# A change to a kernel

A Trainium2 kernel in raw Bass. Each change is traced through the code before it is run; then its result is given, and at the end why.

## The inputs

From the reference program:

~~~python
D_MODEL = 1024
BATCH = 1
SEQ = 512
DEPTH = 2
F32 = jnp.float32
N_BRANCH = 4
ROPE_THETA = 500000.0
NORM_EPS = 1e-6
Q_BLOCK = 128
NEG_INF = -1e30
GDN_HEADS = 4
GDN_DK = 64
GDN_DV = 64
GDN_CONV = 4
GDN_CHUNK = 64
MLA_HEADS = 4
MLA_Q_LORA = 256
MLA_KV_LORA = 128
MLA_NOPE = 64
MLA_ROPE = 32
MLA_DV = 64
RWKV_HEADS = 4
RWKV_DH = 64
RWKV_DECAY_LORA = 64
RWKV_AAA_LORA = 64
RWKV_GATE_LORA = 128
RWKV_GN_EPS = 64e-5
DSA_HEADS = 4
DSA_DH = 64
IDX_HEADS = 8
IDX_DH = 64
IDX_TOPK_MAX = 256
D_FF = 4 * D_MODEL
GDN_QKV = 2 * GDN_HEADS * GDN_DK + GDN_HEADS * GDN_DV
GDN_SPLITS = (GDN_QKV, GDN_HEADS, GDN_HEADS, GDN_HEADS * GDN_DV)
MLA_SPLITS = (MLA_Q_LORA, MLA_KV_LORA, MLA_ROPE)
RWKV_W = RWKV_HEADS * RWKV_DH
RWKV_SPLITS = (RWKV_W, RWKV_W, RWKV_W, RWKV_DECAY_LORA, RWKV_AAA_LORA, RWKV_GATE_LORA)
DSA_W = DSA_HEADS * DSA_DH
DSA_SPLITS = (IDX_HEADS * IDX_DH, IDX_DH, IDX_HEADS, DSA_W, DSA_W, DSA_W)
GATE_SPLITS = (D_MODEL,) * N_BRANCH
~~~

The reference program's inputs, by name, type and shape:

~~~text
x: float32 [1, 512, 1024]
positions: int32 [1, 512]
mix_norm_g: float32 [2, 1024]
w_in: float32 [2, 1024, 7920]
gdn_conv_w: float32 [2, 4, 768]
gdn_a_log: float32 [2, 4]
gdn_dt_bias: float32 [2, 4]
gdn_norm_g: float32 [2, 64]
mla_q_norm_g: float32 [2, 256]
mla_kv_norm_g: float32 [2, 128]
mla_w_uq: float32 [2, 256, 384]
mla_w_ukv: float32 [2, 128, 512]
rwkv_mu: float32 [2, 1024]
rwkv_w0: float32 [2, 256]
rwkv_w_w2: float32 [2, 64, 256]
rwkv_a0: float32 [2, 256]
rwkv_w_a2: float32 [2, 64, 256]
rwkv_w_g2: float32 [2, 128, 256]
rwkv_k_k: float32 [2, 256]
rwkv_k_a: float32 [2, 256]
rwkv_r_k: float32 [2, 4, 64]
rwkv_ln_w: float32 [2, 256]
rwkv_ln_b: float32 [2, 256]
w_out_gdn: float32 [2, 256, 1024]
w_out_mla: float32 [2, 256, 1024]
w_out_rwkv: float32 [2, 256, 1024]
w_out_dsa: float32 [2, 256, 1024]
w_o: float32 [2, 1024, 1024]
mlp_norm_g: float32 [2, 1024]
w_up: float32 [2, 1024, 4096]
w_down: float32 [2, 4096, 1024]
final_norm_g: float32 [1024]
~~~

## The kernel

This version passes the check below. Parts that the changes do not touch are left out, as marked.

~~~python
from contextlib import ExitStack
import numpy as np
import concourse.bass as bass
from concourse import mybir
ALU = mybir.AluOpType
ACT = mybir.ActivationFunctionType
F32 = mybir.dt.float32
F32R = mybir.dt.float32r
I32 = mybir.dt.int32
AX_X = mybir.AxisListType.X
P = 128
T = 512
D = 1024
L = 2
KT = D // P
# ... lines 16 to 35 left out
SPLIT = 2
QUARTERS = 4
def unit_list():
    u = [("rw", i) for i in range(8)] + [("misc", i) for i in range(2)]
    u += [("gd", i) for i in range(8)]
    u += [("merge", 2, i) for i in range(8)]
    u += [("ds", i) for i in range(10)]
    u += [("merge", 0, i) for i in range(4)]
    u += [("cq", i) for i in range(2)]
    u += [("merge", 0, i) for i in range(4, 8)]
    u += [("merge", 3, i) for i in range(8)]
    u += [("merge", 1, i) for i in range(8)]
# ... lines 48 to 58 left out
def _constants():
# ... lines 60 to 71 left out
    parts.append(("first_c", half(-1.0 * level(1).T)))
    for s in LEVELS:
        parts.append((f"level{s}_c", half(level(s))))
# ... lines 75 to 80 left out
    parts.append(("causal", np.where(n[None, :] <= n[:, None], 0.0, NEG)))
# ... lines 82 to 105 left out
    at, cols = 0, []
    for name, a in parts:
# ... lines 108 to 110 left out
        cols.append(a)
# ... lines 112 to 122 left out
def build(nc, x_in, pos_in, wstream, par_in, const_in, tabs, x_dram, out):
    ctx = ExitStack()
    with ctx:
# ... lines 126 to 129 left out
        h_hi = sb("h_hi", [P, KT, T], F32R)
        h_lo = sb("h_lo", [P, KT, T], F32R)
        mg = sb("mg", [P, KT, T])
        ring = sb("ring", [P, RING, KT, P])
        out_ring = sb("out_ring", [P, OUT_RING, 2, P])
        w_hi = sb("w_hi", [P, SPLIT, KT, P], F32R)
        w_lo = sb("w_lo", [P, SPLIT, KT, P], F32R)
# ... lines 137 to 150 left out
        with nc.sbuf_tensor("arena", [P, AQ * T], F32) as arena:
            pass
        parts = sb("parts", [P, 4, KT, T], F32R)
        def ar(q, shape, at=0):
# ... lines 155 to 160 left out
        xT = ar(AQ - KT, (KT, T))
# ... lines 162 to 169 left out
        bank_f = [ctx.enter_context(nc.psum_tensor("bank_f", [P, T], F32))]
        S, per, before, key = {}, {}, {}, {}
# ... lines 172 to 181 left out
        a_full = sem("a_full")
        f_full = sem("f_full")
        v_full = sem("v_full")
# ... lines 185 to 199 left out
        for name, n in (
            ("split_hi", NU), ("split_lo", NU),
# ... lines 202 to 208 left out
            ("g_in", 6), ("g_z", 2), ("g_conv", 6), ("g_sig", 6), ("g_sq", 1), ("g_l2", 4),
# ... lines 210 to 215 left out
            ("d_in", 8), ("d_vf", 2), ("d_v", 2), ("d_ik", 2), ("d_rot", 8), ("d_sc", 24), ("d_acc", 24), ("d_bias", 4),
# ... lines 217 to 221 left out
            ("mg_sig", 32), ("mg_raw", 4), ("mg_done", 32), ("mg_hi", 8), ("mg_lo", 8), ("wo_done", 8), ("up_relu", 32), ("up_sq", 32), ("up_hi", 32), ("up_done", 32), ("g_zs", 1), ("r_s0", 1), ("g_s0", 1), ("down_done", 8 * QUARTERS),
        ):
            ev(name, n)
        def at(l, name, k):
            return l * per[key[name]] + before[name] + k
        class Banks:
# ... lines 228 to 232 left out
            def next(self, pool, done, value=None):
                i = self.used[pool] % len(self.pools[pool])
                self.used[pool] += 1
                sem_, emptied = self.reader[pool][i]
                if value is None:
                    self.counts[key[done]] = self.counts.get(key[done], 0) + 1
                    value = self.counts[key[done]]
                self.reader[pool][i] = (S[done], value)
                return self.pools[pool][i], sem_, emptied
# ... lines 242 to 244 left out
            def next(self):
                self.n += 1
                return self.n
            def bank(self):
                return self.banks[(self.n - 1) % len(self.banks)]
# ... lines 250 to 253 left out
        def merges_to(g):
            return sum(UNITS[i % NU][0] == "merge" for i in range(g))
        block = ctx.enter_context(nc.Block())
        R = dict(
            rw=ar(0, (4, T + 1)), rm=ar(9, (8, T)), sw=ar(5, (2, T)), cs=ar(7, (2, T)), a=ar(35, (2, T)), g=ar(29, (2, T)),
            p=ar(17, (2, T)), pi=ar(19, (2, T)), pe=ar(21, (2, T)), kk=ar(23, (2, T)), tmp=ar(25, (2, T)),
            rt=ar(27, (2, T)), et=ar(0, (2, T)), bd=ar(31, (2, T)), kd=ar(33, (2, T)),
            bh=ar(39, (2, T)), kh=ar(41, (2, T)), bon=ar(43, (2, T)),
            e_tok=ar(17, (TT, 256)), b_tok=ar(19, (TT, 256)), k_tok=ar(21, (TT, 256)), v_tokz=ar(23, (TT, 2, 256)),
# ... lines 263 to 266 left out
        G = dict(
            g_of=gsm[:, 4, :].unsqueeze(2).to_broadcast([P, M, C]),
            ci=mg[:, 0:6, :], zi=mg[:, 4:6, :], co=ar(31, (6, T)), z=ar(13, (2, T)), sig=ar(37, (6, T)), sq=ar(0, (4, T)), rs=ar(37, (4, T)),
# ... lines 270 to 277 left out
        Dv = dict(
            rl=ar(0, (2, T)), sc=ar(2, (T,)), wk=ar(3, (T,)), gt=ar(4, (T,)), eq=ar(5, (T,)), cum=ar(6, (T,)), bias=ar(7, (TT, T)),
            ss=ar(11, (4, T)), iq=ar(15, (4, T)), q=ar(19, (2, T)), k=ar(21, (2, T)), vf=ar(23, (2, T)), pt=ar(23, (2, TT, P)),
# ... lines 281 to 302 left out
        def _(sp):
# ... lines 304 to 309 left out
            for g in range(L * NU):
                l, u = divmod(g, NU)
                if g >= RING:
                    sp.wait_ge(S["split_lo"], g - RING + 1)
                sp.dma_start(ring[:, g % RING, :, :], wstream[g, :, 0:KT * P].rearrange("p (k n) -> p k n", n=P)).then_inc(w_here[g % RING], 16)
                if UNITS[u][0] == "merge":
                    n = merges_to(g)
                    if n >= OUT_RING:
                        sp.wait_ge(S["mg_done"], n - OUT_RING + 1)
                    sp.dma_start(out_ring[:, n % OUT_RING, :, :], wstream[g, :, KT * P:].rearrange("p (k n) -> p k n", n=P)).then_inc(out_here[n % OUT_RING], 16)
# ... lines 320 to 325 left out
                if UNITS[u] == ("merge", 1, 0):
# ... lines 327 to 335 left out
        def _(pool):
            pool.dma_start(par[:], par_in[0]).then_inc(par_here, 16)
            for g in range(L * NU):
                l, u = divmod(g, NU)
                pool.wait_ge(S["split_hi"], g + 1)
                for half in range(2):
                    ks = slice(4 * half, 4 * half + 4)
                    raw = ring[:, g % RING, ks, :]
                    ins = nc.gpsimd.tensor_tensor(w_lo[:, g % SPLIT, ks, :], raw, w_hi[:, g % SPLIT, ks, :].bitcast(F32), ALU.subtract)
                ins.then_inc(S["split_lo"], 1)
# ... lines 346 to 350 left out
                if UNITS[u] == ("ds", 0):
                    pool.wait_ge(tab_out, 64)
                    pool.wait_ge(S["g_u"], at(l, "g_u", 2))
                    pool.dma_start(Dv["tab"], tabs[0].rearrange("k p t -> p k t")).then_inc(tab_d_here, 16)
                if UNITS[u] == ("merge", 3, 2):
# ... lines 356 to 361 left out
        def _(pe):
            mm = nc.tensor.matmul
            banks = Banks()
            unit = [0]
            def begin_unit(want, l):
                g = unit[0]
                assert UNITS[g % NU] == want and g // NU == l, (UNITS[g % NU], want)
                unit[0] += 1
                pe.wait_ge(S["split_hi"], g + 1)
                return g
            def split_product(g, b, hi, lo, sem_name=None, k0=0):
                s = g % SPLIT
                for k in range(KT):
                    if sem_name:
                        pe.wait_ge(S[sem_name], k0 + k + 1)
                    mm(b[:], w_hi[:, s, k, :], hi[:, k, :], start=k == 0, stop=False)
                    mm(b[:], w_hi[:, s, k, :], lo[:, k, :], start=False, stop=False)
                pe.wait_ge(S["split_lo"], g + 1)
                for k in range(KT):
                    ins = mm(b[:], w_lo[:, s, k, :], hi[:, k, :], start=False, stop=k == KT - 1)
                return ins
            def feat_group(want, l, hi, lo, pool, done, sem_name=None, k0=0):
                g = begin_unit(want, l)
                b, reader, emptied = banks.next(pool, done)
                pe.wait_ge(reader, emptied)
                split_product(g, b, hi, lo, sem_name, k0).then_inc(a_full if pool == "a" else v_full, 1)
            def mean_square(l):
# ... lines 389 to 391 left out
                mm(b[:], cst("ones"), sums[1], start=True, stop=True).then_inc(v_full, 1)
            def token_root(l):
# ... lines 394 to 396 left out
                for t in range(TT):
                    ins = mm(b[:, t:t + 1], sums[0][:, t * P:(t + 1) * P], cst("ones")[:, 0:1], start=True, stop=True)
                ins.then_inc(v_full, 1)
                b, reader, emptied = banks.next("v", "n_g", at(l, "n_g", KT))
                pe.wait_ge(reader, emptied)
                pe.wait_ge(S["n_rs"], at(l, "n_rs", 1))
# ... lines 403 to 417 stand in the diff
                    pe.wait_ge(S[output], at(l, output, per[output]))
                merge_outputs(slot, numbers)
            def merge_outputs(slot, numbers):
                for j in range(2):
                    b, reader, emptied = banks.next("v", "mg_done")
                    pe.wait_ge(reader, emptied)
                    n = numbers[j]
                    pe.wait_ge(out_here[n % OUT_RING], 16 * (n // OUT_RING + 1))
# ... lines 426 to 431 stand in the diff
                    numbers.append(merges_to(g))
                    b, reader, emptied = banks.next("f", "mg_raw")
                    banks.counts["mg_sig"] += 1
                    pe.wait_ge(reader, emptied)
                    for k in range(KT):
                        mm(b[:], w_hi[:, g % SPLIT, k, :], h_hi[:, k, :], start=k == 0, stop=False)
                        mm(b[:], w_hi[:, g % SPLIT, k, :], h_lo[:, k, :], start=False, stop=False)
                        if k % 2 == 1:
                            yield
                    pe.wait_ge(S["split_lo"], g + 1)
                    for k in range(KT):
                        ins = mm(b[:], w_lo[:, g % SPLIT, k, :], h_hi[:, k, :], start=False, stop=k == KT - 1)
                        if k == 3:
                            yield
                    ins.then_inc(f_full, 1)
                    yield
# ... lines 448 to 458 left out
            def pair_matrices(lhs, rhs, x):
# ... lines 460 to 463 left out
                for k in range(TT * 2):
                    t, f = divmod(k, 2)
                    for p_ in range(2):
                        cols = quarter(2 * t + p_)
                        last0 = mm(b0[quarter(p_), k * C:(k + 1) * C], lhs[0:C, f, cols], rhs[0:C, f, cols], start=True, stop=True)
                        last1 = mm(b1[quarter(p_), k * C:(k + 1) * C], lhs[C:P, f, cols], rhs[C:P, f, cols], start=True, stop=True)
                last0.then_inc(v_full, 1)
                last1.then_inc(v_full, 1)
            def chunk_products(pool, done, half, lhs, rhs):
                b, reader, emptied = banks.next(pool, done)
                pe.wait_ge(reader, emptied)
                for k in range(M // 2):
                    m = half * M // 2 + k
                    for p_ in range(2):
                        ins = mm(b[quarter(p_), k * C:(k + 1) * C], lhs[quarter(p_), m, :], rhs(m, p_), start=True, stop=True)
# ... lines 479 to 499 left out
            def through(l, x, V, rhs):
# ... lines 501 to 505 left out
                for k in range(2 * TT):
                    f, t = divmod(k, TT)
                    for hp in range(2):
                        h = 2 * f + hp
                        last0 = mm(b0[quarter(hp), k * C:(k + 1) * C], V["e_tok"][0:C, t, quarter(h)], V["x"][0:C, t * H + h, :], start=True, stop=True)
                        last1 = mm(b1[quarter(hp), k * C:(k + 1) * C], V["e_tok"][C:P, t, quarter(h)], V["x"][C:P, t * H + h, :], start=True, stop=True)
# ... lines 512 to 515 left out
            def scan(l, x, V, fill):
                pe.wait_ge(S[x + "_s0"], at(l, x + "_s0", 1))
                pe.wait_ge(S[x + "_wt"], at(l, x + "_wt", 2))
                for c in range(NC):
                    t, par_ = divmod(c, 2)
                    rows = slice(par_ * C, (par_ + 1) * C)
                    if c:
                        pe.wait_ge(S[x + "_s"], at(l, x + "_s", c))
                    b, reader, emptied = banks.next("v", x + "_ws")
                    pe.wait_ge(reader, emptied)
                    for f in range(2):
                        ins = mm(b[rows, f * P:(f + 1) * P], V["wt"][:, f, c * C:(c + 1) * C],
                                 s_z[:, f, :, :], start=True, stop=True)
                    ins.then_inc(v_full, 1)
                    bo, reader, emptied = banks.next("a", x + "_o")
                    pe.wait_ge(reader, emptied)
                    bs, reader, emptied = banks.next("v", x + "_s")
                    pe.wait_ge(reader, emptied)
                    dst_o = [bo[h % 2 * C:(h % 2 + 1) * C, h // 2 * C:(h // 2 + 1) * C] for h in range(H)]
                    dst_s = [bs[h % 2 * C:(h % 2 + 1) * C, h // 2 * C:(h // 2 + 1) * C] for h in range(H)]
                    cols = [slice(h * C, (h + 1) * C) for h in range(H)]
                    for h in range(H):
                        mm(dst_o[h], s_z[:, h // 2, h % 2, :], V["rt"][:, h // 2, c * C:(c + 1) * C], start=h < 2, stop=False)
                        if "ark" in V:
                            mm(dst_o[h], V["v_tokz"][:, t, par_, cols[h]], V["ark"][:, t * H + h, :], start=False, stop=False)
                            mm(dst_s[h], V["k_tok"][:, t, cols[h]], V["v_tokz"][:, t, par_, cols[h]], start=h < 2, stop=False)
                    pe.wait_ge(S[x + "_ws"], at(l, x + "_ws", c + 1))
                    for h in range(H):
                        ins = mm(dst_s[h], V["b_tok"][:, t, cols[h]], un_z[:, par_, cols[h]],
                                 start="ark" not in V, stop="ark" not in V or h >= 2)
                    ins.then_inc(v_full, 1)
                    for h in range(H):
                        ins = mm(dst_o[h], un_z[:, par_, cols[h]], V["arb"][:, t * H + h, :], start=False, stop=h >= 2)
                    ins.then_inc(a_full, 1)
                    fill(c)
            def block_sums(l, need, k, src, tiles, done):
                pe.wait_ge(S[need], at(l, need, k))
                for i in range(tiles):
                    b, reader, emptied = banks.next("v", done)
                    pe.wait_ge(reader, emptied)
                    mm(b[:], cst("blocks"), src[:, i, :], start=True, stop=True).then_inc(v_full, 1)
            def attention(l, x, q_of, k_of, v, fill):
                steps = [(qt, h) for qt in range(TT) for h in range(H)]
                for i in range(len(steps) + 3):
                    if i < len(steps):
# ... lines 561 to 563 left out
                        mm(b[:, 0:(qt + 1) * P], q_of(h, qt), k_of(h, (qt + 1) * P), start=True, stop=True).then_inc(v_full, 1)
# ... lines 565 to 573 left out
                    if i >= 3:
# ... lines 575 to 580 left out
                        for k in range(qt + 1):
                            ins = mm(b[rows, 0:P], v[:, k, h * C:(h + 1) * C], V_pt(x)[:, j % 2, k, :],
# ... lines 583 to 585 left out
            def V_ss(x):
                return (Dv if x == "d" else Mv)["ss"]
            def V_pt(x):
                return (Dv if x == "d" else Mv)["pt"]
            pe.wait_ge(const_here, 16)
            for k in range(KT):
# ... lines 592 to 597 left out
            for l in range(L):
# ... lines 599 to 602 left out
                def project_rw(count):
                    for _ in range(count):
                        i = next(rw)
                        if i == 0:
                            feat_group(("rw", i), l, h_hi, h_lo, "a", "r_in", "n_h", at(l, "n_h", 0))
                        else:
                            feat_group(("rw", i), l, h_hi, h_lo, "a", "r_in")
                def low_rank(weights, act_tile):
                    for f in range(2):
                        b, reader, emptied = banks.next("a", "r_lora")
                        pe.wait_ge(reader, emptied)
                        mm(b[:], weights[:, f * P:(f + 1) * P], act_tile, start=True, stop=True).then_inc(a_full, 1)
# ... lines 615 to 623 left out
                for i in range(2):
                    feat_group(("misc", i), l, h_hi, h_lo, "a", "misc_in")
# ... lines 626 to 631 left out
                feat_group(("gd", 0), l, h_hi, h_lo, "a", "g_in")
                block_sums(l, "r_bsq", 2, R["tmp"], 2, "r_bon")
                for i in range(1, 6):
                    feat_group(("gd", i), l, h_hi, h_lo, "a", "g_in")
# ... lines 636 to 639 left out
                pair_matrices(R["kd"], R["rt"], "r")
                pair_matrices(R["bd"], R["rt"], "r")
                invert(l, "r", R, lambda n: None)
                pe.wait_ge(S["r_tok"], at(l, "r_tok", 8))
                for half in range(2):
# ... lines 645 to 657 stand in the diff
                merge_outputs(0, more)
                pe.wait_ge(S["g_g"], at(l, "g_g", 2))
                for src, rhs in (("g", "upto"), ("g", "after"), ("b", "ident")):
                    for f in range(2):
                        b, reader, emptied = banks.next("a", "g_feat")
                        pe.wait_ge(reader, emptied)
                        for t in range(TT):
                            m = t * H + 2 * f
                            wide = G["g_wide" if src == "g" else "b_wide"][:, m * C:(m + 2) * C]
                            ins = mm(b[:, t * P:(t + 1) * P], wide, cst(rhs), start=True, stop=True)
# ... lines 668 to 670 left out
                mm(b[:, 0:M], cst("upto"), gsm[:, 4, :], start=True, stop=True).then_inc(v_full, 1)
                for half in range(2):
                    chunk_products("v", "g_row", half, G["g_of"], lambda m, p_: cst("upto")[quarter(p_), quarter(p_)])
                merge(l, 2, 0, 2)
                merge(l, 2, 0, 3)
                pe.wait_ge(S["g_prep"], at(l, "g_prep", 1))
                transposes((G["et"], G["vb"], G["bh"]), "g")
                pair_matrices(G["co"][:, 2:4, :], G["kb"], "g")
                pair_matrices(G["co"][:, 2:4, :], G["co"][:, 0:2, :], "g")
# ... lines 680 to 700 stand in the diff
                            mm(b[:], cst(nm), misc[:, 1, :], start=True, stop=True).then_inc(v_full, 1)
                    if 2 <= i:
                        j = i - 2
                        src = Dv["iq"][:, j, :] if j < 4 else Dv["q"][:, j - 4, :] if j < 6 else Dv["k"][:, j - 6, :]
                        b, reader, emptied = banks.next("v", "d_rot")
                        pe.wait_ge(reader, emptied)
                        pe.wait_ge(S["d_in"], at(l, "d_in", j + 1))
                        mm(b[:], cst("rot_d"), src, start=True, stop=True).then_inc(v_full, 1)
                pe.wait_ge(S["d_vf"], at(l, "d_vf", 2))
                for half in range(2):
                    b, reader, emptied = banks.next("a", "d_v")
                    pe.wait_ge(reader, emptied)
                    for t2 in range(2):
                        for f in range(2):
                            t = 2 * half + t2
                            ins = nc.tensor.transpose(b[:, t2 * 256 + f * P:t2 * 256 + (f + 1) * P], Dv["vf"][:, f, t * P:(t + 1) * P], cst("ident"))
                    ins.then_inc(a_full, 1)
                for qt in range(1, TT):
                    if qt > 1:
                        index_scores(qt)
                    merge(l, 0, 1, qt - 1)
                    if qt == 2:
                        for i in range(2):
                            feat_group(("cq", i), l, h_hi, h_lo, "a", "m_in")
                merge(l, 0, 1, 3)
                numbers = []
                pieces = gate_pieces(l, 3, 0, numbers)
                pe.wait_ge(S["d_rot"], at(l, "d_rot", 8))
                pe.wait_ge(S["d_kz"], at(l, "d_kz", 2))
                attention(l, "d", lambda h, qt: Dv["q"][:, h // 2, qt * P:(qt + 1) * P],
                          lambda h, n: Dv["kz"][:, h // 2, h % 2, 0:n], Dv["v"], lambda i: next(pieces) if i in GATE_STEPS else None)
                more = gates(l, 3, 1)
                pe.wait_ge(S["d_o"], at(l, "d_o", 16))
                merge_outputs(0, numbers)
# ... lines 735 to 738 left out
                for k in range(2):
                    ins = mm(b[:], cst("ones"), Mv["sq"][:, k, :], start=k == 0, stop=k == 1)
# ... lines 741 to 743 left out
                mm(b[:], cst("ones"), Mv["sq"][:, 2, :], start=True, stop=True).then_inc(v_full, 1)
                merge(l, 3, 0, 2)
                pe.wait_ge(S["m_c"], at(l, "m_c", 1))
                for h in range(H):
                    b, reader, emptied = banks.next("a", "m_q")
                    pe.wait_ge(reader, emptied)
                    for k in range(2):
                        ins = mm(b[0:96, :], pr("uq")[:, k * 384 + h * 96:k * 384 + (h + 1) * 96], Mv["cq"][:, k, :], start=k == 0, stop=k == 1)
                    ins.then_inc(a_full, 1)
                for h in range(H):
                    b, reader, emptied = banks.next("a", "m_k")
                    pe.wait_ge(reader, emptied)
                    mm(b[0:64, :], pr("ukv")[:, h * P:h * P + C], misc[:, 0, :], start=True, stop=True).then_inc(a_full, 1)
                for half in range(2):
                    b, reader, emptied = banks.next("a", "m_v")
                    pe.wait_ge(reader, emptied)
                    for t2 in range(2):
                        t = 2 * half + t2
                        ins = mm(b[:, t2 * 256:(t2 + 1) * 256], misc[:, 0, t * P:(t + 1) * P],
# ... lines 763 to 766 left out
                mm(b[0:96, :], cst("rot_m")[64:96, 0:96], misc[64:96, 1, :], start=True, stop=True).then_inc(v_full, 1)
                for h in range(H):
# ... lines 769 to 771 left out
                    mm(b[0:96, :], cst("rot_m")[0:96, 0:96], Mv["q"][0:96, h, :], start=True, stop=True).then_inc(v_full, 1)
                merge(l, 3, 0, 3)
# ... lines 774 to 777 left out
                numbers = []
                pieces = gate_pieces(l, 1, 0, numbers)
                attention(l, "m", lambda h, qt: Mv["q"][0:96, h, qt * P:(qt + 1) * P],
                          lambda h, n: Mv["k"][0:96, h, 0:n], Mv["v"], lambda i: next(pieces) if i in GATE_STEPS else None)
                more = gates(l, 1, 1)
                pe.wait_ge(S["m_o"], at(l, "m_o", 16))
                merge_outputs(1, numbers)
                merge_outputs(1, more)
                for i in range(2, 4):
                    merge(l, 1, 1, i)
                for i in range(8):
                    if i == 0:
                        feat_group(("wo", i), l, mg_hi, mg_lo, "v", "wo_done", "mg_lo", at(l, "mg_lo", 0))
                    else:
                        feat_group(("wo", i), l, mg_hi, mg_lo, "v", "wo_done")
                for q in range(QUARTERS + 1):
                    if q < QUARTERS:
                        for i in range(8):
                            if q == 0 and i == 0:
                                feat_group(("up", i), l, h_hi, h_lo, "a", "up_relu", "n_h", at(l, "n_h", 8))
                                mean_square(l)
                            else:
                                feat_group(("up", 8 * q + i), l, h_hi, h_lo, "a", "up_relu")
                    if q >= 1:
                        for i in range(8):
                            hi, lo = up_hi[(q - 1) % 2], up_lo[(q - 1) % 2]
                            if i == 0:
                                feat_group(("down", q - 1, i), l, hi, lo, "v", "down_done", "up_done", at(l, "up_done", 8 * (q - 1)))
                            else:
                                feat_group(("down", q - 1, i), l, hi, lo, "v", "down_done")
# ... lines 808 to 818 left out
        def _(act):
            act_fn = nc.scalar.activation
            filled = Filled(bank_a)
            filled_f = Filled(bank_f)
            def bank_m(b):
                return b[:].rearrange("p (m n) -> p m n", n=C)
            def invert(l, x, V, fill):
                for half in range(2):
                    act.wait_ge(a_full, filled.next())
                    b = filled.bank()
                    act_fn(V["t"][:, half * M // 2:(half + 1) * M // 2, :], bank_m(b), ACT.Copy).then_inc(S[x + "_ti"], 1)
                for n in range(len(LEVELS)):
                    fill(n)
            def tok(l, x, V, names):
                for nm in names:
                    for half in range(2):
                        act.wait_ge(a_full, filled.next())
                        b = filled.bank()
                        if nm == "v_tokz":
                            for p in range(2):
                                rows = slice(p * C, (p + 1) * C)
                                last = act_fn(V[nm][rows, 2 * half:2 * half + 2, p, :],
                                              b[rows, :].rearrange("p (t n) -> p t n", n=256), ACT.Copy)
                        else:
                            last = act_fn(V[nm][:, 2 * half:2 * half + 2, :], b[:].rearrange("p (t n) -> p t n", n=256), ACT.Copy)
                        last.then_inc(S[x + "_tok"], 1)
            def after_inverse(l, x, V):
                for p_ in range(2):
# ... lines 847 to 849 left out
                    act_fn(wt[:, :, p_, :], bank_m(b), ACT.Copy).then_inc(S[x + "_wt"], 1)
                for half in range(2):
                    act.wait_ge(a_full, filled.next())
                    b = filled.bank()
                    act_fn(V["up"][:, 2 * half:2 * half + 2, :], b[:].rearrange("p (t n) -> p t n", n=256), ACT.Copy).then_inc(S[x + "_u"], 1)
            def outputs(l, x, V, fill):
                for c in range(NC):
                    act.wait_ge(a_full, filled.next())
                    b = filled.bank()
                    act_fn(V["o"][:, :, c * C:(c + 1) * C], b[:, 0:P].rearrange("p (f n) -> p f n", n=C), ACT.Copy).then_inc(S[x + "_o"], 1)
                    fill(c)
            sigs = [0]
            def merge_sig(l):
                for _ in range(2):
# ... lines 864 to 868 left out
                    act_fn(sg[:, n % 2, :], b[:], ACT.Sigmoid).then_inc(S["mg_sig"], 1)
                    sigs[0] += 1
                    split_next()
            def piecewise_sig(l, i):
                if i in (GATE_STEPS[5], GATE_STEPS[11]):
                    act.wait_ge(f_full, filled_f.next())
                    n = sigs[0] + (i == GATE_STEPS[11])
                    if n >= 2:
# ... lines 877 to 884 stand in the diff
                    sigs[0] += 1
            units = [0]
            def split_next():
                g = units[0]
                if g < L * NU:
                    act.wait_ge(w_here[g % RING], 16 * (g // RING + 1))
                    act_fn(w_hi[:, g % SPLIT, :, :], ring[:, g % RING, :, :],
                           ACT.Copy).then_inc(S["split_hi"], 1)
                    units[0] += 1
# ... lines 894 to 897 left out
            def norm_root(l, parts=True):
                act.wait_ge(S["n_rec"], at(l, "n_rec", 1))
                act_fn(root, root, ACT.Sqrt).then_inc(S["n_rs"], 1)
                if parts:
                    for k in range(KT):
                        act.wait_ge(S["n_g"], at(l, "n_g", k + 1))
                        act_fn(h_hi[:, k, :], mg[:, k, :], ACT.Copy).then_inc(S["n_hi"], 1)
            def attention(l, x, V, fill):
                steps = [(qt, h) for qt in range(TT) for h in range(H)]
                for i in range(len(steps) + 3):
# ... lines 908 to 912 left out
                    if 2 <= i < len(steps) + 2:
# ... lines 914 to 919 left out
                        act_fn(V["pt"][:, j % 2, 0:qt + 1, :], b[:, 0:(qt + 1) * P].rearrange("p (k n) -> p k n", n=P), ACT.Copy).then_inc(S[x + "_pt"], 1)
                    fill(i)
            split_next()
            split_next()
            for l in range(L):
                if l == 0:
                    for k in range(KT):
# ... lines 927 to 934 left out
                def take_rw(i):
# ... lines 936 to 939 left out
                    act_fn(R["rw"][:, i % 4, 1:T + 1], b[:], ACT.Copy).then_inc(S["r_in"], 1)
                    split_next()
                def take_low_rank(name, bias):
                    for f in range(2):
# ... lines 944 to 947 left out
                        else:
                            act_fn(R[name][:, f, :], b[:], ACT.Copy).then_inc(S["r_lora"], 1)
# ... lines 950 to 971 left out
                for i in range(2):
                    act.wait_ge(a_full, filled.next())
                    b = filled.bank()
                    act_fn(misc[:, i, :], b[:], ACT.Copy).then_inc(S["misc_in"], 1)
                    split_next()
                act.wait_ge(a_full, filled.next())
                b = filled.bank()
                act_fn(ab[:, :, :], b[:].rearrange("p (t n) -> p t n", n=P)[:, :, 96:112], ACT.Copy).then_inc(S["ab_in"], 1)
                for i in range(6):
                    act.wait_ge(a_full, filled.next())
                    b = filled.bank()
                    act_fn(G["ci"][:, i, :], b[:], ACT.Copy).then_inc(S["g_in"], 1)
                    split_next()
                act.wait_ge(S["r_feat"], at(l, "r_feat", 4))
                tok(l, "r", R, ("e_tok", "v_tokz", "b_tok", "k_tok"))
# ... lines 987 to 1001 stand in the diff
                act.wait_ge(S["r_gr"], at(l, "r_gr", 1))
                act_fn(R["sq"], R["sq"], ACT.Sqrt).then_inc(S["r_gs"], 1)
                merge_sig(l)
                merge_sig(l)
                act.wait_ge(S["g_t1"], at(l, "g_t1", 1))
# ... lines 1007 to 1010 left out
                for i in range(6):
# ... lines 1012 to 1015 left out
                    act_fn(dst, b[:], ACT.Exp if i < 4 else ACT.Copy).then_inc(S["g_feat"], 1)
# ... lines 1017 to 1019 left out
                    act_fn(G["d"][:, ms, :], G["d"][:, ms, :], ACT.Exp).then_inc(S["g_d"], 1)
                act.wait_ge(S["g_l2r"], at(l, "g_l2r", 1))
                act_fn(G["rs"], G["rs"], ACT.Sqrt).then_inc(S["g_l2s"], 1)
                merge_sig(l)
                merge_sig(l)
                act.wait_ge(S["g_prep"], at(l, "g_prep", 1))
# ... lines 1026 to 1032 stand in the diff
                        i = 8 * (qt - 1) + h
                        act.wait_ge(a_full, filled.next())
                        b = filled.bank()
# ... lines 1036 to 1045 stand in the diff
                    b = filled.bank()
                    dst = Dv["iq"][:, i, :] if i < 4 else Dv["q"][:, i - 4, :] if i < 6 else Dv["k"][:, i - 6, :]
                    act_fn(dst, b[:], ACT.Copy).then_inc(S["d_in"], 1)
                    split_next()
                for f in range(2):
                    act.wait_ge(a_full, filled.next())
                    b = filled.bank()
                    act_fn(Dv["vf"][:, f, :], b[:], ACT.Copy).then_inc(S["d_vf"], 1)
                    split_next()
                for half in range(2):
                    act.wait_ge(a_full, filled.next())
                    b = filled.bank()
                    act_fn(Dv["v"][:, 2 * half:2 * half + 2, :], b[:].rearrange("p (t n) -> p t n", n=256), ACT.Copy).then_inc(S["d_v"], 1)
                for qt in range(1, TT):
                    if qt > 1:
                        rectify(qt)
                    merge_sig(l)
                    if qt == 2:
                        for j in range(2):
                            act.wait_ge(a_full, filled.next())
                            b = filled.bank()
                            act_fn(Mv["cq"][:, j, :], b[:], ACT.Copy).then_inc(S["m_in"], 1)
# ... lines 1068 to 1074 stand in the diff
                merge_sig(l)
                for h in range(H):
                    act.wait_ge(a_full, filled.next())
                    b = filled.bank()
                    act_fn(Mv["q"][0:96, h, :], b[0:96, :], ACT.Copy).then_inc(S["m_q"], 1)
                for h in range(H):
                    act.wait_ge(a_full, filled.next())
                    b = filled.bank()
                    act_fn(Mv["k"][0:64, h, :], b[0:64, :], ACT.Copy).then_inc(S["m_k"], 1)
                for half in range(2):
                    act.wait_ge(a_full, filled.next())
                    b = filled.bank()
# ... lines 1087 to 1093 stand in the diff
                        merge_sig(l)
                    for m in range(mg_tile, mg_tile + 2):
                        act.wait_ge(S["mg_done"], at(l, "mg_done", 24 + m + 1))
                        act_fn(mg_hi[:, m, :], mg[:, m, :], ACT.Copy).then_inc(S["mg_hi"], 1)
                    mg_tile += 2
                act.wait_ge(x_back, 16 * (l + 1))
                for m in range(8):
                    act.wait_ge(S["wo_done"], at(l, "wo_done", m + 1))
                    act_fn(h_hi[:, m, :], xT[:, m, :], ACT.Copy, scale=pr("mlp_g", m)).then_inc(S["n_hi"], 1)
                    split_next()
                    square(l, 1, m)
                for q in range(QUARTERS + 1):
                    if q < QUARTERS:
                        for i in range(8):
# ... lines 1108 to 1115 left out
                            split_next()
                    if q >= 1:
                        for m in range(8):
# ... lines 1119 to 1121 left out
                            split_next()
            norm_root(L, False)
            for half in range(2):
                for t in range(TT):
                    act.wait_ge(a_full, filled.next())
                    b = filled.bank()
                    act_fn(xout[:, t, half * T:(half + 1) * T], b[:], ACT.Copy).then_inc(S["o_tok"], 1)
        @block.vector
        def _(dve):
# ... lines 1131 to 1154 left out
            def norm(l, gain, parts=True):
# ... lines 1156 to 1163 left out
                for k in range(KT + 1):
                    if k < KT:
                        ins = v.scalar_tensor_tensor(mg[:, k, :], xT[:, k, :], pr(gain, k), b[:], MUL, MUL)
                        ins.then_inc(S["n_g"], 1)
                    if parts and k >= 1:
                        dve.wait_ge(S["n_hi"], at(l, "n_hi", k))
                        v.tensor_tensor(h_lo[:, k - 1, :], mg[:, k - 1, :], h_hi[:, k - 1, :].bitcast(F32), SUB).then_inc(S["n_h"], 1)
            def low_part(l, k):
                dve.wait_ge(S["n_hi"], at(l, "n_hi", KT + k + 1))
                v.scalar_tensor_tensor(h_lo[:, k, :], xT[:, k, :], pr("mlp_g", k), h_hi[:, k, :].bitcast(F32), MUL, SUB).then_inc(S["n_h"], 1)
# ... lines 1174 to 1210 left out
            def scan(l, x, V, fill):
                v.memset(s_z[:], 0.0).then_inc(S[x + "_s0"], 1)
                dve.wait_ge(S[x + "_s0"], reached(x + "_s0"))
                dve.wait_ge(S[x + "_u"], at(l, x + "_u", 2))
                for c in range(NC):
                    t, par_ = divmod(c, 2)
                    rows = slice(par_ * C, (par_ + 1) * C)
                    dve.wait_ge(v_full, filled.next())
                    b = filled.bank()
                    v.tensor_tensor(un_z[rows, par_, :], V["up"][rows, t, :], b[rows, 0:4 * C], SUB).then_inc(S[x + "_ws"], 1)
                    dve.wait_ge(S[x + "_ws"], reached(x + "_ws"))
                    dve.wait_ge(v_full, filled.next())
                    b = filled.bank()
                    for h in range(H):
                        f, hp = divmod(h, 2)
                        hr = slice(hp * C, (hp + 1) * C)
                        ins = v.scalar_tensor_tensor(out=s_z[hr, f, hp, :], in0=s_z[hr, f, hp, :], scalar=pc[hr, f, c:c + 1],
                                                     in1=b[hr, f * C:(f + 1) * C], op0=MUL, op1=ADD)
                    ins.then_inc(S[x + "_s"], 1)
                    dve.wait_ge(S[x + "_s"], reached(x + "_s"))
                    fill(c)
            merged = [0]
            def merge(l, first=False):
                for _ in range(2):
# ... lines 1235 to 1238 left out
                    dve.wait_ge(S["mg_sig"], n + 1)
# ... lines 1240 to 1282 left out
            for k in range(KT):
# ... lines 1284 to 1289 left out
            add_square(0, 0, KT - 1)
            for l in range(L):
# ... lines 1292 to 1379 left out
                def conv(c):
# ... lines 1381 to 1385 left out
                    v.scalar_tensor_tensor(y[:, 3:T], G["ci"][:, c, 0:T - 3], pr("conv", 4 * c), y[:, 3:T], MUL, ADD).then_inc(S["g_conv"], 1)
                    dve.wait_ge(S["g_conv"], reached("g_conv"))
# ... lines 1388 to 1399 left out
                scan(l, "r", R, lambda c: None)
# ... lines 1401 to 1432 left out
                merge(l, True)
                merge(l, True)
# ... lines 1435 to 1447 left out
                tt(G["z"], G["zi"], G["bh"], MUL)
# ... lines 1449 to 1474 left out
                merge(l, True)
                merge(l, True)
# ... lines 1477 to 1481 left out
                scan(l, "g", G, lambda c: None)
# ... lines 1483 to 1497 left out
                cos, sin = Dv["tab"][:, 0, :], Dv["tab"][:, 1, :]
                link(v.memset(Dv["ikz"], 0.0))
                dve.wait_ge(v_full, filled.next())
                b = filled.bank()
                for hp in range(2):
                    hr = slice(hp * C, (hp + 1) * C)
                    ins = v.tensor_tensor(Dv["ikz"][hr, hp, :], b[hr, :], cos[hr, :], MUL)
# ... lines 1505 to 1508 left out
                v.tensor_tensor(Dv["tmp"], b[:], sin, MUL).then_inc(S["d_ik"], 1)
                dve.wait_ge(S["d_ik"], reached("d_ik"))
                for hp in range(2):
                    hr = slice(hp * C, (hp + 1) * C)
                    tt(Dv["ikz"][hr, hp, :], Dv["ikz"][hr, hp, :], Dv["tmp"][hr, :], ADD)
                def select(qt):
                    i = 8 * (qt - 1)
                    n = (qt + 1) * P
                    sc, wk, gt, eq, cum = (Dv[x_][:, 0:n] for x_ in ("sc", "wk", "gt", "eq", "cum"))
                    for h in range(8):
                        dve.wait_ge(S["d_sc"], at(l, "d_sc", i + 1))
                        iw, rl = ab[:, qt, 8 + h:9 + h], Dv["rl"][:, i % 2, 0:n]
# ... lines 1521 to 1541 left out
                    v.tensor_scalar(Dv["bias"][:, qt, 0:n], gt, -NEG, NEG, MUL, ADD).then_inc(S["d_bias"], 1)
                    dve.wait_ge(S["d_bias"], reached("d_bias"))
                for i in range(8):
                    if i == 4:
                        select(1)
                    x_ = Dv["iq"][:, i, :] if i < 4 else Dv["q"][:, i - 4, :] if i < 6 else Dv["k"][:, i - 6, :]
                    dve.wait_ge(v_full, filled.next())
                    b = filled.bank()
                    tt(Dv["tmp"], b[:], sin, MUL)
                    tt(x_, x_, cos, MUL)
                    v.tensor_tensor(x_, x_, Dv["tmp"], ADD).then_inc(S["d_rot"], 1)
                    dve.wait_ge(S["d_rot"], reached("d_rot"))
                for hp in range(2):
                    v.tensor_scalar(Dv["kz"][:, :, hp, :], Dv["k"], hm[hp], None, MUL).then_inc(S["d_kz"], 1)
                    dve.wait_ge(S["d_kz"], reached("d_kz"))
                for qt in range(1, TT):
                    if qt > 1:
                        select(qt)
                    merge(l)
                merge(l)
                attention(l, "d", Dv, C ** -0.5, lambda qt: Dv["bias"][:, qt, 0:(qt + 1) * P] if qt else cst("causal"), 0, lambda i: None)
# ... lines 1563 to 1572 left out
                merge(l)
                merge(l)
# ... lines 1575 to 1589 left out
                merge(l)
# ... lines 1591 to 1606 left out
                merge(l)
                attention(l, "m", Mv, 96 ** -0.5, lambda qt: Mv["bias"][:, (3 - qt) * P:T], 1, lambda i: None)
                for i in range(5):
                    if i < 4:
                        merge(l)
# ... lines 1612 to 1616 left out
                for m in range(KT):
# ... lines 1618 to 1624 left out
                low_part(l, KT - 1)
                add_square(l, 1, KT - 1)
                inverse_mean_square()
                for q in range(QUARTERS + 1):
# ... lines 1629 to 1637 left out
                    if q >= 1:
                        for m in range(KT):
# ... lines 1640 to 1646 left out
                add_square(l + 1, 0, KT - 1)
            norm(L, "fin_g", False)
def stream_layout(w):
# ... lines 1650 to 1653 left out
    for l in range(L):
        wi = w["w_in"][l]
        for u, unit in enumerate(UNITS):
# ... lines 1657 to 1660 left out
            elif kind == "gd":
# ... lines 1662 to 1669 left out
            elif kind == "ds":
# ... lines 1671 to 1674 left out
            elif kind == "merge":
                br = unit[1]
                c = GATE0 + D * br + P * i
                dst[:, 0:8] = tiles(wi[:, c:c + P])
                dst[:, 8:10] = tiles(w_outs[br][l][:, P * i:P * (i + 1)])
# ... lines 1680 to 1690 left out
        at, n = PAR[name]
# ... lines 1692 to 1730 left out
~~~

## The check

Each version is built for the chip and then run in the instruction-level simulator with its race detector on. The run must end, and the outputs must be finite and agree with the reference within bounds. A version can fail by a data race, a semaphore race, a deadlock, NaN or inf, wrong values, a read of memory that it has not written, or a refusal by the build. The simulator fills memory that was never written with NaN and refuses most reads of bytes that still belong to an earlier tile.

## Change 1, to the kernel above

~~~diff
--- before.py
+++ after.py
@@ -403,15 +403,14 @@
                 for t in range(TT):
                     ins = mm(b[:, t * P:(t + 1) * P], root[:, t:t + 1].to_broadcast([P, P]), cst("ident"), start=True, stop=True)
                 ins.then_inc(v_full, 1)
+            def gate(l, br, m):
+                g = begin_unit(("merge", br, m), l)
+                b, reader, emptied = banks.next("a", "mg_sig")
+                pe.wait_ge(reader, emptied)
+                split_product(g, b, h_hi, h_lo).then_inc(a_full, 1)
+                return merges_to(g)
             def gates(l, br, i):
-                numbers = []
-                for j in range(2):
-                    g = begin_unit(("merge", br, 2 * i + j), l)
-                    numbers.append(merges_to(g))
-                    b, reader, emptied = banks.next("a", "mg_sig")
-                    pe.wait_ge(reader, emptied)
-                    split_product(g, b, h_hi, h_lo).then_inc(a_full, 1)
-                return numbers
+                return [gate(l, br, 2 * i), gate(l, br, 2 * i + 1)]
             def merge(l, br, slot, i, output=None):
                 numbers = gates(l, br, i)
                 if output:
@@ -426,6 +425,24 @@
                     for k in range(2):
                         ins = mm(b[:], out_ring[:, n % OUT_RING, k, :], yo[:, slot, k, :], start=k == 0, stop=k == 1)
                     ins.then_inc(v_full, 1)
+            def unit_pieces(l, wants, done):
+                for want in wants:
+                    g = begin_unit(want, l)
+                    b, reader, emptied = banks.next("f", done)
+                    pe.wait_ge(reader, emptied)
+                    hi, lo = w_hi[:, g % SPLIT], w_lo[:, g % SPLIT]
+                    for k in range(KT):
+                        mm(b[:], hi[:, k, :], h_hi[:, k, :], start=k == 0, stop=False)
+                        mm(b[:], hi[:, k, :], h_lo[:, k, :], start=False, stop=False)
+                        if k in (2, 5):
+                            yield
+                    pe.wait_ge(S["split_lo"], g + 1)
+                    for k in range(KT):
+                        ins = mm(b[:], lo[:, k, :], h_hi[:, k, :], start=False, stop=k == KT - 1)
+                        if k == 1:
+                            yield
+                    ins.then_inc(f_full, 1)
+                    yield
             def gate_pieces(l, br, i, numbers):
                 for j in range(2):
                     g = begin_unit(("merge", br, 2 * i + j), l)
@@ -645,13 +662,13 @@
                     chunk_products("v", "r_y1", half, R["akk"], lambda m, p_: R["v_tokz"][quarter(p_), m // H, p_, quarter(m % H)])
                 pe.wait_ge(S["r_y1"], at(l, "r_y1", 2))
                 through(l, "r", R, R["y1"])
-                scan(l, "r", R, lambda c: None)
-                feat_group(("gd", 6), l, h_hi, h_lo, "a", "g_z")
+                pieces = unit_pieces(l, [("gd", 6), ("gd", 7)], "g_z")
+                scan(l, "r", R, lambda c: next(pieces))
                 block_sums(l, "r_o", NC, R["o"], 2, "r_mean")
-                feat_group(("gd", 7), l, h_hi, h_lo, "a", "g_z")
+                numbers = [gate(l, 2, 0)]
                 block_sums(l, "r_sq2", 1, R["sq"], 2, "r_gv")
+                numbers.append(gate(l, 2, 1))
                 block_sums(l, "g_sq", 1, G["sq"], 4, "g_l2")
-                numbers = gates(l, 2, 0)
                 more = gates(l, 2, 1)
                 pe.wait_ge(S["r_out"], at(l, "r_out", 1))
                 merge_outputs(0, numbers)
@@ -680,21 +697,22 @@
                 invert(l, "g", G, lambda n: None)
                 pe.wait_ge(S["g_tok"], at(l, "g_tok", 6))
                 through(l, "g", G, G["v_tok"])
-                scan(l, "g", G, lambda c: None)
+                pieces = unit_pieces(l, [("ds", 0), ("ds", 1)], "d_in")
+                scan(l, "g", G, lambda c: next(pieces))
                 def index_scores(qt):
                     for h in range(8):
                         b, reader, emptied = banks.next("a", "d_sc")
                         pe.wait_ge(reader, emptied)
                         mm(b[:, 0:(qt + 1) * P], Dv["iq"][:, h // 2, qt * P:(qt + 1) * P], Dv["ikz"][:, h % 2, 0:(qt + 1) * P],
                            start=True, stop=True).then_inc(a_full, 1)
-                for i in range(10):
+                for i in range(2, 10):
                     if i == 7:
                         pe.wait_ge(S["d_rot"], at(l, "d_rot", 4))
                         index_scores(1)
-                    if i == 1:
+                    if i == 3:
                         block_sums(l, "g_sq2", 1, G["sq2"], 2, "g_gv")
                     feat_group(("ds", i), l, h_hi, h_lo, "a", "d_in" if i < 8 else "d_vf")
-                    if i == 1:
+                    if i == 2:
                         for nm in ("dup", "dup_rot"):
                             b, reader, emptied = banks.next("v", "d_ik")
                             pe.wait_ge(reader, emptied)
@@ -877,8 +895,8 @@
                         act.wait_ge(S["mg_done"], n - 1)
                     act_fn(sg[:, n % 2, :], filled_f.bank()[:], ACT.Copy).then_inc(S["mg_raw"], 1)
                     split_next()
-            def late_sig(l):
-                act.wait_ge(S["mg_raw"], filled_f.n)
+            def late_sig(l, n):
+                act.wait_ge(S["mg_raw"], at(l, "mg_raw", n))
                 for _ in range(2):
                     n = sigs[0]
                     act_fn(sg[:, n % 2, :], sg[:, n % 2, :], ACT.Sigmoid).then_inc(S["mg_sig"], 1)
@@ -987,15 +1005,15 @@
                 invert(l, "r", R, lambda n: None)
                 after_inverse(l, "r", R)
                 def conv_sigmoid(c):
+                    if c in (3, 7):
+                        act.wait_ge(f_full, filled_f.next())
+                        act.wait_ge(S["g_conv"], at(l, "g_conv", 6))
+                        act_fn(G["zi"][:, c // 4, :], filled_f.bank()[:], ACT.Copy).then_inc(S["g_z"], 1)
+                        split_next()
                     if 2 <= c:
                         act.wait_ge(S["g_conv"], at(l, "g_conv", c - 1))
                         act_fn(G["sig"][:, c - 2, :], conv_out(c - 2), ACT.Sigmoid).then_inc(S["g_sig"], 1)
                 outputs(l, "r", R, conv_sigmoid)
-                for i in range(2):
-                    act.wait_ge(a_full, filled.next())
-                    b = filled.bank()
-                    act_fn(G["zi"][:, i, :], b[:], ACT.Copy).then_inc(S["g_z"], 1)
-                    split_next()
                 act_fn(gsm[:, 5, :], ab[:, :, 4:8], ACT.Sigmoid)
                 act.wait_ge(S["g_z"], at(l, "g_z", 2))
                 act_fn(G["bh"], G["zi"], ACT.Sigmoid).then_inc(S["g_zs"], 1)
@@ -1026,7 +1044,12 @@
                 tok(l, "g", G, ("e_tok", "v_tok", "b_tok"))
                 invert(l, "g", G, lambda n: None)
                 after_inverse(l, "g", G)
-                outputs(l, "g", G, lambda c: None)
+                def take_first(c):
+                    if c in (3, 7):
+                        act.wait_ge(f_full, filled_f.next())
+                        act_fn(Dv["iq"][:, c // 4, :], filled_f.bank()[:], ACT.Copy).then_inc(S["d_in"], 1)
+                        split_next()
+                outputs(l, "g", G, take_first)
                 def rectify(qt):
                     n = (qt + 1) * P
                     for h in range(8):
@@ -1036,10 +1059,10 @@
                         if i >= 2:
                             act.wait_ge(S["d_acc"], at(l, "d_acc", i - 1))
                         act_fn(Dv["rl"][:, i % 2, 0:n], b[:, 0:n], ACT.Relu).then_inc(S["d_sc"], 1)
-                for i in range(8):
+                for i in range(2, 8):
                     if i == 7:
                         rectify(1)
-                    if i == 2:
+                    if i == 4:
                         act.wait_ge(S["g_gr"], at(l, "g_gr", 1))
                         act_fn(G["sq2"], G["sq2"], ACT.Sqrt).then_inc(S["g_gs"], 1)
                     act.wait_ge(a_full, filled.next())
@@ -1068,7 +1091,7 @@
                             split_next()
                 merge_sig(l)
                 attention(l, "d", Dv, lambda i: piecewise_sig(l, i))
-                late_sig(l)
+                late_sig(l, 2)
                 merge_sig(l)
                 act.wait_ge(S["m_rec"], at(l, "m_rec", 1))
                 act_fn(Mv["rs"], Mv["rs"], ACT.Sqrt).then_inc(S["m_rs"], 1)
@@ -1087,7 +1110,7 @@
                     act_fn(Mv["v"][:, 2 * half:2 * half + 2, :], b[:].rearrange("p (t n) -> p t n", n=256), ACT.Copy).then_inc(S["m_v"], 1)
                 merge_sig(l)
                 attention(l, "m", Mv, lambda i: piecewise_sig(l, i))
-                late_sig(l)
+                late_sig(l, 4)
                 mg_tile = 0
                 for i in range(4):
                     if i:
~~~

### Trace

1. Hunks in order.
 - `gate` is factored out of `gates`: pool "a", `mg_sig`, `a_full`.
 - `unit_pieces` is new: bank "f", `f_full`, two reads of `w_hi`/`w_lo` slots.
 - PE, r-scan: gd 6 and gd 7 move into the scan; gates (2,0) and (2,1) go between the block sums.
 - PE, g-scan: ds 0 and ds 1 move into the scan. The loop is `range(2, 10)`; `block_sums(... "g_gv")` goes from i==1 to i==3, and the dup/dup_rot pair from i==1 to i==2.
 - ACT: `late_sig(l, n)`, `conv_sigmoid` takes `g_z`, `take_first` takes `d_in`, and the ds loop starts at 2 with the `g_gr` wait at i==4.
 - No hunk touches the vector block.

2. Does the generator finish in the scan? Each unit yields at k=2, k=5, at k=1 of the low loop, and after `ins.then_inc(f_full, 1)`: four yields. Two units give eight, and `scan` calls `fill(c)` for c=0..7 (NC is 8: T=512, chunks of 64). The first `f_full` falls at c=3 and the second at c=7, which are the trips where ACT executes `if c in (3, 7)`. No StopIteration, no tail left unissued.

3. Unit order and splits. PE takes gd 5, gd 6, gd 7, merge (2,0), (2,1), which is the UNITS order, so the assertion holds. ACT is two splits ahead: when gd 5 is taken, gd 7 is split. At c=3 ACT waits `f_full` for gd 6, then its `split_next` overwrites that slot, whose readers have finished. The same holds at c=7.

4. Bank f. gd 7 waits for `g_z` of gd 6, which ACT raises at c=3. ds 0 waits for the second `g_z`, and ds 1 for the first `d_in` of this layer. `gate_pieces` then waits for the second `d_in`. `filled_f.n` now includes four other fills per layer, so replacing it with `at(l, "mg_raw", n)`, n=2 then 4, is necessary and gives 4l+2 and 4l+4.

5. `zi` is `mg[:, 4:6]` and overlaps `ci` 4 and 5. The move to c=3 could overwrite convolution input; `act.wait_ge(S["g_conv"], at(l, "g_conv", 6))` closes that. Could this wait block the scan? The vector scan is called with `lambda c: None`, so convolutions do not run inside it. The conv calls are left out. If some came after the scan, ACT would stop at c=3; the printed definition of `conv` precedes the scan, but this cannot be settled further.

6. `Dv["iq"]` 0 and 1 are arena quarters 15 and 16, now written during the g-scan. Printed G tiles there: `z` is 13–14, `co` 31–36, `sig` 37–42, `sq` 0–3, `rs` 37–40. The rest of G is left out, so this stays open.

7. New order on PE's pool "v" after the g-scan, with old beside it.
 - Old: i=1 gives `g_gv` twice, then feat ds 1, then dup and dup_rot (`d_ik` twice); i=2 gives `d_rot` for j=0. Sequence: g_gv, g_gv, d_ik, d_ik, d_rot0.
 - New, i=2: `if i == 3` is false; feat ds 2; `if i == 2` issues dup and dup_rot; `if 2 <= i` issues rot_d for j=0. i=3: the block sums `g_gv` twice, then feat ds 3. Sequence: d_ik, d_ik, d_rot0, g_gv, g_gv.

8. Does the vector engine follow this new order? It consumes by `dve.wait_ge(v_full, filled.next())` and `filled.bank()`, a plain count through the banks, so its program order must equal PE's. After `scan(l, "g", ...)` come lines 1483 to 1497, left out, then `link(v.memset(Dv["ikz"], 0.0))`, the dup bank, dup_rot into `Dv["tmp"]`, then the `d_rot` loop. That printed part has no place for two `g_gv` reads before the d_rot loop except the left-out lines ahead of it, matching the old order. The vector code was not changed, so it still takes g_gv first.

9. So the vector engine's next fill, meant as a mean of squares, is the dup product, and the next is dup_rot. Nothing names the payload: `v_full` is already high enough. The orders disagree whatever the bank count.

10. What happens next? Trace PE at i=3. It needs two more "v" banks before feat ds 3. The eight PSUM banks (2 KiB each, 512 fp32) have one taken by `bank_f`, leaving seven for "a" and "v"; their split is not printed. With four in "v", the second g_gv tile wants the bank that dup occupied; with three, the first does. Its recorded reader is `d_ik`, so PE waits for `d_ik` of this layer.

11. Who raises `d_ik`? The vector engine, after the ikz multiplies, which follow the norm tail. That tail raises `g_gr`, and ACT answers with `g_gs` (`act_fn(G["sq2"], G["sq2"], ACT.Sqrt)`). ACT does this at i==4, after taking ds 2 and ds 3. PE issues ds 3 only after the block sums. If the vector engine waits for `g_gs` before ikz, the cycle is: PE waits `d_ik`, vector waits `g_gs`, ACT waits `a_full` for ds 3, PE has not issued ds 3. The `g_gs` wait itself lies in left-out lines, but its place before ikz is the natural reading of the old schedule.

12. With five or more "v" banks, PE would get past i=3. The vector engine would then use dup values, which can be negative, as mean squares; a square root of such a value gives NaN, or otherwise wrong values. That is the alternative ending.

13. Weighing. The certain fault is the swapped production order on "v" against an unchanged consumer. With three or four banks in that pool it closes a cycle of waits in layer 0, before any output exists; with more it becomes NaN or wrong numbers. Steps 5 and 6 remain open but are reached no more surely. The forecast is a deadlock.

Verdict before the run: it deadlocks (chance of passing: 4 in 100).

### Result

The version failed with a data race.

~~~text
RaceCondition: Single-core race (core 0)
WRITE(arena) without proper synchronization with prior op READ(arena) which is PE instruction #2491, but this WRITE is only synchronized with PE instructions through #2488.
Prior Instruction I-4466 :  PE Matmult wait:S[g_s]>=8 out=[dt.float32@bank_v2_set:[[512, 128], [1, 512]]] in=[dt.float32@arena_set+4608:[[23040, 128], [1, 512]], dt.float32@consts_set+256:[[1922, 128], [1, 128]]] start_tensor_calc=True stop_tensor_calc=True tile_size=(128, 128) tile_position=(0, 0)  update:S[v_full]++1
Current Instruction I-17360 : DVE TensorScalarPtr wait:S[v_full]>=136 out=[dt.float32@arena_set+4608:[[23040, 128], [1, 512]]] in=[dt.float32@bank_v3_set:[[512, 128], [1, 512]], 0.015625, 0.000001] op0=AluOpType.mult reverse0=False op1=AluOpType.add reverse1=False apply_transpose=False is_tensor_scalar_addr=False is_scalar_tensor_tensor=False is_tensor_tensor_scan=False negate_second_output=False  update:S[g_gv]++1
~~~

## Trying a fix

Steps 7 to 9 found it. DVE's first `g_gv`, at `v_full` 136, takes the dup product in `bank_v3`; PE read #2491, `g_gv` into `bank_v2`, is three matmuls past #2488. Issuing `block_sums` at `i == 2` restores the consumer's order; moving `d_ik` would also move `d_rot`.

~~~diff
--- before.py
+++ after.py
@@ -710,5 +710,5 @@
                         pe.wait_ge(S["d_rot"], at(l, "d_rot", 4))
                         index_scores(1)
-                    if i == 3:
+                    if i == 2:
                         block_sums(l, "g_sq2", 1, G["sq2"], 2, "g_gv")
                     feat_group(("ds", i), l, h_hi, h_lo, "a", "d_in" if i < 8 else "d_vf")
~~~

PE now fills g_gv, g_gv, d_ik, d_ik, d_rot0, the old order, so the in-place write of `sq2` follows its read. Units ds 2 and ds 3 need neither `g_gs` nor `d_ik`, so ACT can reach its root at `i == 4` without a cycle. The open risk is that `iq` tiles 2 and 3 are now written before the `g_gr` wait, and that left-out G tiles may share their arena quarters. A pass is more likely. Chance of passing: 77 in 100.

The patched version passed the check.

The run confirms the restored order in the simulator; the patched version was not run on a chip. The patch cures the fault, since each fill again meets its consumer, and ds 0 and ds 1 stay in the scan. It gives up the overlap of ds 2 with the wait for `g_sq2`. The forecast's risk over G tiles rested on left-out lines, and the check reported no conflict there.

## Why change 1 failed

The rule comes from the code: vector takes "v" banks by count (`filled.next()`, `filled.bank()`), so PE must fill them in vector's order.

In the original order a fill of the sum itself preceded vector's write over `sq2`. Vector's `g_gv` lines are left out, but the message shows that write: it takes `bank_v3` and writes at `arena_set+4608`, where PE's read also starts.

A chip would be harmed: the engines are independent processors, the Trainium skill's architecture page says, and vector would use dup's values even if the overlap fell harmlessly.

The trace in hindsight. Steps 7 to 9 found the swapped order, but step 13's ranking, "With three or four banks in that pool it closes a cycle of waits", was wrong as a forecast: in the run the race is met first, whether or not that cycle closes. For four banks, step 10 followed only PE's second sum into the `d_ik` wait. No step asked where vector writes when it takes dup as a `g_gv` fill. `act_fn(G["sq2"], G["sq2"], ACT.Sqrt)` shows that the result stands in `sq2`, the very tile `block_sums` reads. The message implies four banks: the first sum waits for `S[g_s]>=8`, so it reuses `bank_v2` after the scan's last fill there, with dup, dup_rot and the first `d_rot` between. With four banks step 10's own count lets the first sum run, and nothing orders its read before that write. Step 12 also limited the misuse of dup's values to five or more banks, though four already allow it. The wait cycle of step 11 may still follow the race; not run. The patched version has restored the order, so neither applies to it.

To carry over. When a change reorders PSUM fills consumed by a bare count, compare with the consumer's order, then ask which memory the consumer overwrites after taking the wrong fill, before settling on a deadlock.
